# A change to a kernel

A Trainium2 kernel in raw Bass. Each change is traced through the code before it is run; then its result is given, and at the end why.

## The inputs

From the reference program:

~~~python
D_MODEL = 1024
BATCH = 1
SEQ = 512
DEPTH = 2
DEC_BATCH = 8
DEC_SEQ = 4
PAST_LEN = 256
PAGE_SIZE = 128
N_A = DEPTH // 2
N_B = DEPTH - N_A
RWKV_HEAD = 64
RWKV_H = D_MODEL // RWKV_HEAD
LORA_DECAY = 64
LORA_A = 64
LORA_V = 32
LORA_G = 160
GN_EPS = 64e-5
N_HEADS = 16
HEAD_DIM = 64
N_KV = 4
GROUP = N_HEADS // N_KV
CMP_STRIDE = 16
CMP_LEN = 2 * CMP_STRIDE
CMP_HID = 2 * HEAD_DIM
SEL_BLOCK = 64
N_SEL = 16
WINDOW = 512
Q_BLOCK = 64
QROW_BUDGET = 256
D_FF = 2816
RMS_EPS = 1e-6
NEG_INF = -1e30
FORCED_SCORE = 1e4
kernel_name = 'yoco_rwkv7_nsa_macaron_step'
RWKV_PARAMS = ('rw_mu', 'rw_w_rkv', 'rw_w0', 'rw_w1', 'rw_w2', 'rw_a0', 'rw_a1', 'rw_a2',
               'rw_g1', 'rw_g2', 'rw_k_k', 'rw_k_a', 'rw_r_k', 'rw_lnx_w', 'rw_lnx_b', 'rw_w_o')
~~~

The reference program's inputs, by name, type and shape:

~~~text
x_prompt: float32 [1, 512, 1024]
x_sample: float32 [8, 4, 1024]
cache_cs: float32 [20, 128, 4, 4, 64]
cache_win: float32 [8, 256, 2, 4, 64]
state_shift: float32 [1, 8, 1024]
state_wkv: float32 [1, 8, 16, 64, 64]
page_table: int32 [8, 2]
norm_g: float32 [2, 3, 1024]
ffn_w_in: float32 [2, 2, 1024, 5632]
ffn_w_out: float32 [2, 2, 2816, 1024]
rw_mu: float32 [1, 6, 1024]
rw_w_rkv: float32 [1, 3, 1024, 1024]
rw_w0: float32 [1, 1024]
rw_w1: float32 [1, 1024, 64]
rw_w2: float32 [1, 64, 1024]
rw_a0: float32 [1, 1024]
rw_a1: float32 [1, 1024, 64]
rw_a2: float32 [1, 64, 1024]
rw_g1: float32 [1, 1024, 160]
rw_g2: float32 [1, 160, 1024]
rw_k_k: float32 [1, 1024]
rw_k_a: float32 [1, 1024]
rw_r_k: float32 [1, 16, 64]
rw_lnx_w: float32 [1, 1024]
rw_lnx_b: float32 [1, 1024]
rw_w_o: float32 [1, 1024, 1024]
rw_v0: float32 [0, 1024]
rw_v1: float32 [0, 1024, 32]
rw_v2: float32 [0, 32, 1024]
kv_norm_g: float32 [1024]
kv_w: float32 [1024, 1536]
cmp_pos: float32 [2, 32, 64]
cmp_w1: float32 [2, 2048, 128]
cmp_w2: float32 [2, 128, 64]
b_w_in: float32 [1, 1024, 1072]
b_w_o: float32 [1, 1024, 1024]
final_g: float32 [1024]
~~~

## The kernel

This version passes the check below. Parts that the changes do not touch are left out, as marked.

~~~python
import math
from contextlib import ExitStack
import numpy as np
import concourse.bass as bass
from concourse import mybir
F32 = mybir.dt.float32
F32R = mybir.dt.float32r
I32 = mybir.dt.int32
ALU = mybir.AluOpType
ACT = mybir.ActivationFunctionType
AX = mybir.AxisListType.X
P = 128
D = 1024
DT = D // P
SEQ, DEC_B, DEC_T = 512, 8, 4
TOK = SEQ + DEC_B * DEC_T
HALF = TOK // 2
# ... lines 18 to 21 left out
NH, HD, NKV = 16, 64, 4
PAST, PAGE = 256, 128
# ... lines 24 to 28 left out
RMS_EPS, GN_EPS = 1e-6, 64e-5
# ... lines 30 to 43 left out
S_A, S_R, S_B, S_K, S_V, S_XR, S_XK = (i * SLOT for i in (1, 2, 3, 4, 5, 6, 7))
# ... lines 45 to 49 left out
CHB = S_XR
# ... lines 51 to 58 left out
ATAB = VTOK + 2560
# ... lines 60 to 82 left out
C_ID, C_ONE, C_BLK, C_HSEL, C_RESET = 0, 128, 256, 384, 512
C_MP = C_RESET + TOK
C_MD = C_MP + 9 * 64
C_I = C_MD + 5 * 32
C_SEQ = C_I + 64
C_PAR = C_SEQ + 8
(Q_G00, Q_G01, Q_G02, Q_G10, Q_G11, Q_G12, Q_KVN, Q_FIN, Q_MU, Q_W0, Q_A0, Q_KK, Q_KA, Q_RK, Q_LNW,
 Q_LNB) = (0, 1, 2, 3, 4, 5, 6, 7, 8, 14, 15, 16, 17, 18, 19, 20)
NPAR = 22
C_ALL = C_PAR + NPAR * 8
M_STRICT, M_INCL, M_LOW, M_UP = 0, 1, 2, 3
# ... lines 94 to 99 stand in the diff
def constants():
    c = np.zeros((P, C_ALL), np.float32)
    c[:, C_ID:C_ID + P] = np.eye(P)
    c[:, C_ONE:C_ONE + P] = 1.0
    same = (np.arange(P)[:, None] // HD) == (np.arange(P)[None, :] // HD)
    c[:, C_BLK:C_BLK + P] = same
    hs = np.zeros((P, DT, NH), np.float32)
    for ft in range(DT):
        hs[np.arange(P), ft, 2 * ft + np.arange(P) // HD] = 1.0
# ... lines 109 to 121 left out
    own = t // DEC_T == s // DEC_T
# ... lines 123 to 154 left out
class Steps:
    def __init__(self, engine, sem):
        self.engine, self.sem, self.n = engine, sem, 0
    def do(self, instruction):
        instruction.then_inc(self.sem, 1)
        self.n += 1
        return self.n
    def wait(self, n=None):
        self.engine.wait_ge(self.sem, self.n if n is None else n)
def program(nc, I, O):
    with ExitStack() as ctx:
        def sb(name, shape, dt=F32):
            return ctx.enter_context(nc.sbuf_tensor(name, shape, dt))
        def sem(name):
            return ctx.enter_context(nc.semaphore(name))
        base = -(-nc.sbuf_base // 32) * 32
# ... lines 171 to 177 stand in the diff
        hh, hl = split_at("hh", HH, FTA, TOK), split_at("hl", HL, FTA, TOK)
        wh, wl = split_at("wh", WH, 2, RAW), split_at("wl", WL, 2, RAW)
        const = sb("const", [P, C_ALL])
        sg = sb("sg", [P, 2, TOK])
        wc = sb("wc", [P, DT, 16])
        st = sb("st", [P, DT, HD])
        sm = sb("sm", [P, 2, 16])
        cbias = sb("cbias", [P, 4])
        ptab = sb("ptab", [1, DEC_B * NPG], I32)
        pst = ctx.enter_context(nc.psum_tensor("banks", [P, 8, 512], F32))
        def ar(off, *shape, p0=0, p1=P):
            n = 1
            for x in shape:
                n *= x
            v = arena[p0:p1, off:off + n]
            if len(shape) == 2:
                v = v.rearrange("p (a b) -> p a b", a=shape[0])
            elif len(shape) == 3:
                v = v.rearrange("p (a b c) -> p a b c", a=shape[0], b=shape[1])
            elif len(shape) == 4:
                v = v.rearrange("p (a b c d) -> p a b c d", a=shape[0], b=shape[1], c=shape[2])
            return v
# ... lines 200 to 203 left out
        blk = const[:, C_BLK:C_BLK + P]
        hsel = const[:, C_HSEL:C_HSEL + DT * NH].rearrange("p (f h) -> p f h", f=DT)
        reset = const[:, C_RESET:C_RESET + TOK]
        def par(q, ft):
            return const[:, C_PAR + q * 8 + ft:C_PAR + q * 8 + ft + 1]
        def halves(ap):
            return ap.rearrange("p (h c) -> p h c", h=2)
        def bank2(b):
            return pst[:, b:b + 2, 0:HALF]
# ... lines 213 to 215 left out
        t_a, t_r, t_b, t_k, t_v = (ar(x, DT, TOK) for x in (S_A, S_R, S_B, S_K, S_V))
        t_ar = ar(S_A, 2, DT, TOK)
        w_w1, w_a1, w_g1 = ar(LORA, DT, 64), ar(LORA + 512, DT, 64), ar(LORA + 1024, DT, 160)
        w_w2, w_a2 = ar(LORA + 2304, D, p1=64), ar(LORA + 3328, D, p1=64)
        gs = ar(GS, 2, TOK)
        shift0 = ar(SHIFT0, DT, DEC_B)
        w_g2a, w_g2b = ar(G2, D), ar(G2 + 1024, D, p1=32)
        expand = ar(G2 + 1024, D, p0=32, p1=48)
        bc = ar(BC, TOK, p0=32, p1=48)
        shifts = ar(BC + TOK, DT, 9)
        tmp = [ar(LORA + n * TOK, TOK) for n in range(8)]
# ... lines 227 to 233 stand in the diff
        kvT = ar(KV, 12, TOK)
        cmpT = ar(CMPT, 2, 2, CMPTOK)
        cw1 = ar(CW1, 2, 32, P)
        chid = ar(CSM, 4, 2, 160)
        cpos = ar(CSM + 1280, 2, 32, p1=64)
        cw2 = ar(CSM + 1344, 2, HD)
        cred = ar(CSM + 1472, 2, P, p1=64)
        ctmp = ar(CSM + 1728, 32, P, p1=64)
        kcmp = ar(TAIL, 2, 160)
        vcmp_p, vcmp_d = ar(TAIL + 320, 256, p1=32), ar(TAIL + 576, 256)
        v_slc, v_win, v_new = ar(VTOK, 4, 256), ar(VTOK + 1024, 4, 256), ar(VTOK + 2048, 2, 256, p1=32)
        kwin_c, kslc_c = ar(KWIN_C, DEC_B, 2, PAST), ar(KSLC_C, DEC_B * NPG, 2, PAGE)
        vslc_c, vwin_c = ar(VSLC_C, DEC_B * NPG, 256), ar(VWIN_C, DEC_B * NPG, 256)
# ... lines 247 to 264 left out
        oh_done, o_split, keys_kept, eps_set = sem("oh_done"), sem("o_split"), sem("keys_kept"), sem("eps_set")
# ... lines 266 to 275 left out
        temps_free, bonus_done, shifts_done, shift_out = (
            sem("temps_free"), sem("bonus_done"), sem("shifts_done"), sem("shift_out"))
        filled = [sem(f"buf{b}_filled") for b in range(4)]
# ... lines 279 to 288 stand in the diff
        cmp_mm, cmp_ev, win_out = sem("cmp_mm"), sem("cmp_ev"), sem("win_out")
        table_in, caches_in, vwin_in, att_in = sem("table_in"), sem("caches_in"), sem("vwin_in"), sem("att_in")
        vt_mm, vt_ev = sem("vt_mm"), sem("vt_ev")
# ... lines 292 to 300 left out
        g_p = sb("g_p", [P, 4, 48])
# ... lines 302 to 304 left out
        def _(sp):
# ... lines 306 to 329 left out
            for half in range(2):
                sp.dma_start(hT[:, 4 * half:4 * half + 4], I["x"][:, 4 * half:4 * half + 4])\
                    .then_inc(x_in[half], 16)
# ... lines 333 to 351 left out
            sp.wait_ge(win_out, 16 * (4 + DEC_B))
        @block.tensor
        def _(pe):
# ... lines 355 to 367 left out
            def times(bank, s, tile, ah, al, start, stop):
                w = slice(tile * P, (tile + 1) * P)
                for wt, a, first, last in ((wh, ah, start, False), (wh, al, False, False), (wl, ah, False, stop)):
                    for half in range(2):
                        ins = mm(pst[:, bank + half, 0:HALF], wt[:, s, w], a[:, half * HALF:(half + 1) * HALF],
# ... lines 373 to 407 left out
            def ffn(f, n):
                split_stage(f"inA{f}", xn_ready(n))
# ... lines 410 to 422 stand in the diff
                                              src[:, ft, half * HALF:(half + 1) * HALF],
                                              start=(ft == 0), stop=(ft == DT - 1))
                        last.then_inc(multiplied[s], 1)
            fills = [0, 0, 0, 0]
            def fill(b):
                if fills[b]:
                    pe.wait_ge(emptied[b], fills[b])
                fills[b] += 1
                return pst[:, 2 * b:2 * b + 2, :]
            def got(b):
                pe.wait_ge(emptied[b], fills[b])
# ... lines 434 to 530 left out
            for u in range(5):
# ... lines 532 to 557 left out
                if u < 4:
                    for q in range(2):
# ... lines 560 to 589 left out
                        last.then_inc(filled[0], 1)
# ... lines 591 to 600 left out
                        last.then_inc(filled[1], 1)
# ... lines 602 to 609 left out
                        last.then_inc(filled[2], 1)
                else:
                    pe.wait_ge(s0_in, 16)
# ... lines 613 to 617 left out
                    last.then_inc(filled[3], 1)
# ... lines 619 to 625 left out
                    last.then_inc(filled[1], 1)
# ... lines 627 to 630 left out
                    last.then_inc(filled[0], 1)
                    got(0)
                    buf = wide(fill(2))
# ... lines 634 to 637 left out
                    last.then_inc(filled[2], 1)
                    got(2)
                    buf = wide(fill(1))
                    for h in range(NH):
                        r, co = cols(h, 0, 32)
                        o = (h % 2) * 512 + (h // 2) * 64
                        f = slice(64 * (h % 2), 64 * (h % 2) + 64)
# ... lines 645 to 676 stand in the diff
                                      start=True, stop=True)
                        else:
                            mm(buf[:, half, 0:HALF], w_g2a[:, ft * P:(ft + 1) * P], gs[:, 0, t],
                               start=True, stop=False)
# ... lines 681 to 689 stand in the diff
            pe.wait_ge(xn_done, 2)
            project("kv", xn)
            for b in (0, 1):
                pe.wait_ge(taken[b], STAGES["kv"][0] + 3)
            pe.wait_ge(kv_done, 1)
            pe.wait_ge(cache_cmp_in, 16 * DEC_B * NPG)
# ... lines 696 to 818 left out
            def sample_values(u):
# ... lines 820 to 824 left out
                for x in range(2):
# ... lines 826 to 837 left out
                    mm(both(out), v_new[:, 0, c], both(pt[0:32, 5, :]), start=False, stop=False,
                       skip_group_check=True)
                    last = mm(both(out), v_new[:, 1, c], both(pt[0:32, 6, :]), start=False, stop=True,
                              skip_group_check=True)
# ... lines 842 to 863 left out
        def _(act):
# ... lines 865 to 882 left out
            def squares(name, n, tiles):
                k0 = STAGES[name][0]
                def finish(i, s):
                    act.wait_ge(taken[s], i + k0 + 1)
                    for m in range(tiles):
# ... lines 888 to 890 left out
                        act.activation(sg[:, x, :], hT[:, bass.ds(t, 1), :].rearrange("p o c -> p (o c)"),
                                       ACT.Square).then_inc(sq_done, 1)
# ... lines 893 to 899 stand in the diff
                        act.wait_ge(xr_done, splits * DT + ft + 1)
                        act.activation(xh[:, ft, :], xr[:, ft, :], ACT.Copy).then_inc(xh_done, 1)
            def ffn(f, n, following=None):
                def hidden(name, before):
                    k0 = STAGES[name][0]
                    def finish(i, s):
                        act.wait_ge(multiplied[s], i + k0 + 1)
                        act.wait_ge(hid_done[s], i + before)
                        act.activation(halves(sg[:, s, :]), bank2(4 * s), ACT.Silu).then_inc(gate_done[s], 1)
                        act.wait_ge(taken[s], i + k0 + 1)
                        act.activation(hh[:, bass.ds(2 * i + s, 1), :].rearrange("p o c -> p (o c)"),
                                       sg[:, s, :], ACT.Copy).then_inc(hid_hi[s], 1)
# ... lines 912 to 921 left out
            seen = [0, 0, 0, 0]
            def empty(b):
                seen[b] += 1
                act.wait_ge(filled[b], seen[b])
                return pst[:, 2 * b:2 * b + 2, :]
            def skip(*bs):
# ... lines 928 to 934 stand in the diff
                act.wait_ge(acc_step, ft)
                act.activation(sg[:, ft % 2, :], hT[:, ft, :], ACT.Square).then_inc(sq_done, 1)
# ... lines 937 to 940 left out
            for n, (fn, out) in enumerate(((ACT.Tanh, sg[0:64, 0, :]), (ACT.Copy, sg[0:64, 1, :]),
# ... lines 942 to 946 left out
                act.activation(halves(out), pst[0:m, 2 * n:2 * n + 2, 0:HALF], fn).then_inc(lora_act, 1)
# ... lines 948 to 956 left out
            for n in range(2 * pairs):
                s = n % 2
                act.wait_ge(multiplied[s], k0 + n // 2 + 1)
                for m in range(2):
                    ins = act.activation(halves(t_v[:, 2 * n + m, :]), bank2(4 * s + 2 * m), ACT.Copy)
                ins.then_inc(taken[s], 1)
            k0 = STAGES["rk"][0]
            for m in range(DT):
# ... lines 965 to 971 left out
                act.activation(EX, KP, ACT.Exp, scale=-DECAY).then_inc(exps_done, 1)
                act.wait_ge(multiplied[s], k0 + m // 2 + 1)
                act.activation(halves(KR), bank2(2), ACT.Copy)
                act.activation(halves(RR), bank2(0), ACT.Copy).then_inc(taken[s], 1)
                act.wait_ge(kkmax_done, m + 1)
                act.activation(SQ, SQ, ACT.Sqrt).then_inc(kkroot_done, 1)
            act.wait_ge(bonus_mm, DT)
            act.activation(halves(bc), pst[32:48, 6:8, 0:HALF], ACT.Copy).then_inc(bonus_done, 1)
# ... lines 980 to 982 left out
            for u in range(5):
                n = P if u < 4 else 32
                levels = LEVELS_P if u < 4 else LEVELS_D
                for b, dst in ((0, V_), (1, B_), (2, K_)):
                    act.activation(dst[0:n], flat(empty(b)[0:n]), ACT.Copy).then_inc(emptied[b], 1)
                skip(3, 0, 1, 2, 3)
                for x in range(len(levels)):
                    if u < 4:
                        act.activation(PP, flat(empty(0)), ACT.Copy).then_inc(emptied[0], 1)
                    else:
                        src = flat(empty(0)[0:32]).rearrange("p (a c) -> p a c", a=NH)[:, :, 0:32]
# ... lines 994 to 996 left out
                if u < 4:
                    for q in range(2):
                        r = slice(64 * q, 64 * q + 64)
                        act.activation(PP[r], flat(empty(3)[r]), ACT.Copy).then_inc(emptied[3], 1)
                        act.activation(UU[r], flat(empty(0)[r]), ACT.Copy).then_inc(emptied[0], 1)
                        t0 = u * P + 64 * q
                        buf = empty(1)
                        for p in range(2):
                            f = slice(64 * p, 64 * p + 64)
                            ins = act.activation(t_r[f, :, t0:t0 + 64],
                                                 buf[f, p, :].rearrange("p (f t) -> p f t", f=DT), ACT.Copy)
                        ins.then_inc(emptied[1], 1)
                        skip(2)
                else:
                    act.activation(PP[0:32], flat(empty(3)[0:32]), ACT.Copy).then_inc(emptied[3], 1)
                    buf = empty(1)
                    for p in range(2):
                        f = slice(64 * p, 64 * p + 64)
                        ins = act.activation(y0[f].rearrange("p f x t -> p (f x t)"), buf[f, p, :], ACT.Copy)
                    ins.then_inc(emptied[1], 1)
                    skip(0)
                    act.activation(UU[0:32], flat(empty(2)[0:32]), ACT.Copy).then_inc(emptied[2], 1)
                    skip(1)
# ... lines 1020 to 1032 stand in the diff
            ffn(1, 3)
            norm(3, None)
            k0, pairs, _ = STAGES["kv"]
            for n in range(2 * pairs):
                s = n % 2
                act.wait_ge(multiplied[s], k0 + n // 2 + 1)
                for m in range(2):
                    ins = act.activation(halves(kvT[:, 2 * n + m, :]), bank2(4 * s + 2 * m), ACT.Copy)
                ins.then_inc(taken[s], 1)
# ... lines 1042 to 1049 left out
            for kv in range(2):
                act.wait_ge(cmp_mm, 2 + kv)
                for p in range(2):
                    act.activation(chid[:, 2 * kv + p, :, 0:NBLK],
                                   pst[:, 2 * kv + p, 0:2 * NBLK].rearrange("p (x n) -> p x n", x=2),
                                   ACT.Gelu_apprx_tanh, bias=cbias[:, kv:kv + 1]).then_inc(cmp_ev, 1)
# ... lines 1056 to 1060 left out
            for n in range(10):
                act.wait_ge(vt_mm, n + 1)
                b = n % 4
                if n < 8:
                    dst, m = (v_slc, v_win)[n // 4][:, n % 4, :], P
                else:
                    dst, m = v_new[:, n - 8, :], 32
                act.activation(dst, pst[0:m, b, 0:256], ACT.Copy).then_inc(vt_ev, 1)
            act.wait_ge(kv_out, 16)
            split("inA2", 0, 0)
            for ft in range(DT):
                act.wait_ge(acc_step, EV * 4 + ft)
                act.activation(sg[:, ft % 2, :], hT[:, ft, :], ACT.Square).then_inc(sq_done, 1)
# ... lines 1074 to 1077 left out
            for n in range(2 * pairs):
# ... lines 1079 to 1082 left out
                for m in range(2):
                    ins = act.activation(halves(qT[:, 2 * n + m, :]), bank2(4 * s + 2 * m), ACT.Copy,
                                         scale=HD ** -0.5)
                ins.then_inc(taken[s], 1)
            act.wait_ge(gate_mm, 1)
            act.activation(halves(gT), pst[0:48, 0:2, 0:HALF], ACT.Sigmoid).then_inc(gate_sig, 1)
# ... lines 1089 to 1095 left out
            def exps(e):
# ... lines 1097 to 1099 left out
                for n, c in enumerate((slice(1024, 1024 + NCMP), slice(0, nk), slice(512, 512 + nk))):
                    ins = act.activation(s[:, c], s[:, c], ACT.Exp, bias=sm[:, x, 4 + n:5 + n],
# ... lines 1102 to 1115 left out
            for u in range(4):
# ... lines 1117 to 1119 left out
                for n, c in enumerate((slice(0, 128), slice(128, 416), slice(416, 704))):
                    ins = act.activation(s[:, c], s[:, c], ACT.Exp, bias=sm[:, x, 4 + n:5 + n],
# ... lines 1122 to 1141 left out
        def _(dve):
            own = Steps(dve, dve_step)
            do = own.do
# ... lines 1145 to 1170 left out
            def norm(n, q, splits=None, last=False):
                dve.wait_ge(root_done, n + 1)
                do(dve.reciprocal(sg[:, 1, :], sg[:, 0, :]))
                own.wait()
# ... lines 1175 to 1178 left out
                dst = xn if splits is None else xr
                for ft in range(DT):
                    ins = dve.scalar_tensor_tensor(out=dst[:, ft, :], in0=hT[:, ft, :], scalar=par(q, ft),
                                                   in1=sg[:, 1, :], op0=ALU.mult, op1=ALU.mult)
                    if last:
                        ins.then_inc(y_done, 1)
                    elif splits is not None:
                        ins.then_inc(xr_done, 1)
# ... lines 1187 to 1190 left out
                elif not last:
                    ins.then_inc(xn_done, 1)
# ... lines 1193 to 1209 left out
            def add(name, tiles, factor, n=None):
                k0 = STAGES[name][0]
                def finish(i, s):
                    dve.wait_ge(multiplied[s], i + (k0 + 1))
                    for m in range(tiles):
                        dst = hT[:, bass.ds((2 * i + s) * tiles + m, 1), :]\
                            .rearrange("p o (h c) -> p (o h) c", h=2)
                        ins = dve.scalar_tensor_tensor(out=dst, in0=bank2(4 * s + 2 * m), scalar=factor,
                                                       in1=dst, op0=ALU.mult, op1=ALU.add)
                    ins.then_inc(taken[s], 1)
# ... lines 1220 to 1223 left out
            seen = [0, 0, 0, 0]
            def empty(b):
                seen[b] += 1
                dve.wait_ge(filled[b], seen[b])
                return pst[:, 2 * b:2 * b + 2, :]
            def skip(*bs):
# ... lines 1230 to 1236 stand in the diff
            for ft in range(DT):
                sum_square(0, ft, ft % 2)
            split("inA0", 0, 0)
# ... lines 1240 to 1246 left out
            do(dve.tensor_tensor(xx[:, :, 1:SEQ], xn[:, :, 0:SEQ - 1], xn[:, :, 1:SEQ], ALU.subtract))
            do(dve.tensor_scalar(xx[:, :, 0:1], xn[:, :, 0:1], -1.0, None, ALU.mult))
            do(dve.tensor_tensor(dx[:, :, :, 1:DEC_T], dv[:, :, :, 0:DEC_T - 1], dv[:, :, :, 1:DEC_T], ALU.subtract))
# ... lines 1250 to 1252 left out
            own.wait()
            for c, dst in ((3, xs_w), (4, xs_a), (5, xs_g), (0, xs_r), (1, xs_k), (2, xs_v)):
                for ft in range(DT):
                    ins = dve.scalar_tensor_tensor(out=dst[:, ft, :], in0=xx[:, ft, :], scalar=par(Q_MU + c, ft),
                                                   in1=xn[:, ft, :], op0=ALU.mult, op1=ALU.add)
                ins.then_inc(xs_done, 1)
# ... lines 1259 to 1265 left out
            for m in range(DT):
# ... lines 1267 to 1277 left out
                own.wait()
                dve.tensor_tensor(SQ, KK_, KK_, ALU.mult).then_inc(kksq_done, 1)
                dve.wait_ge(kksum_done, m + 1)
                dve.tensor_scalar(halves(SQ), bank2(4), 1e-24, None, ALU.max).then_inc(kkmax_done, 1)
# ... lines 1282 to 1284 left out
                own.wait()
# ... lines 1286 to 1290 left out
                own.wait()
                do(dve.tensor_tensor(KK_, KK_, SQ, ALU.mult))
                own.wait()
# ... lines 1294 to 1300 left out
                dve.tensor_tensor(t_k[:, m, :], KP, EN, ALU.mult).then_inc(temps_free, 1)
# ... lines 1302 to 1309 left out
            for u in range(5):
# ... lines 1311 to 1320 left out
                dve.wait_ge(emptied[3], seen[3])
                do(dve.tensor_tensor(by_head(XT[0:n], c), by_head(ABT[0:n], c), mask(M_UP), ALU.mult))
                own.wait()
                dve.tensor_tensor(by_head(X_[0:n], c), by_head(X_[0:n], c), eye, ALU.add).then_inc(emptied[0], 1)
                dve.tensor_tensor(by_head(XT[0:n], c), by_head(XT[0:n], c), eye, ALU.add).then_inc(xt_ready, 1)
# ... lines 1326 to 1328 left out
                dve.wait_ge(emptied[0], seen[0])
                dve.wait_ge(xt_ready, u + 1)
                for x in range(len(levels)):
# ... lines 1332 to 1339 left out
                    if x < len(levels) - 1:
                        dve.wait_ge(emptied[1], seen[1])
                        dve.wait_ge(emptied[2], seen[2])
                if u < 4:
                    for q in range(2):
# ... lines 1345 to 1347 left out
                        dve.tensor_tensor(st[:], st[:], buf, ALU.add).then_inc(emptied[2], 1)
                        dve.wait_ge(emptied[2], seen[2])
                        w = wc[:, :, 2 * u + q:2 * u + q + 1].to_broadcast([P, DT, HD])
                        dve.tensor_tensor(st[:], st[:], w, ALU.mult).then_inc(st_ready, 1)
                        st_ready_n[0] += 1
                else:
                    skip(3)
                    dve.wait_ge(emptied[3], seen[3])
                    skip(1)
                    buf = flat(empty(0)[0:32]).rearrange("p (f k i) -> p k f i", f=DT, k=2)
                    pp = PP[0:32].rearrange("p (k f i) -> p k f i", k=2, f=DT)
                    for k in range(2):
# ... lines 1360 to 1365 stand in the diff
                        f = slice(64 * p, 64 * p + 64)
                        src = buf[f, p, :].rearrange("p (f t) -> p f t", f=DT)[:, :, 0:32]
# ... lines 1368 to 1373 stand in the diff
                        dve.wait_ge(emptied[b], seen[b])
                        w = wc[:, ft, 8:16].unsqueeze(2).to_broadcast([P, DEC_B, HD])
# ... lines 1376 to 1407 stand in the diff
            finish = add("wo", 2, 1.0, 2)
            with dve.Fori(0, STAGES["wo"][1]) as i:
# ... lines 1410 to 1412 left out
            dve.wait_ge(wkv_out, 32)
# ... lines 1414 to 1416 left out
            for kv in range(2):
                dve.wait_ge(cprod, kv + 1)
                dve.tensor_reduce(cred[:, kv, :], ctmp.rearrange("p s c -> p c s"), AX, ALU.add)\
# ... lines 1420 to 1435 left out
            own.wait()
            g0 = g_p[:, 0, :].rearrange("p (h c) -> p h c", c=3)[:, :, 0]
            dve.wait_ge(att_in, 16)
            dve.tensor_scalar(g0, g0, cbias[:, 2:3], None, ALU.mult).then_inc(gates_done, 1)
# ... lines 1440 to 1443 left out
            for x in range(2):
                for p in range(2):
                    f = slice(64 * p, 64 * p + 64)
                    src = qT[f, 4 * x:4 * x + 4, SEQ:TOK].rearrange("p g (b t) -> p g b t", t=DEC_T)
                    dst = qbd[f, x].rearrange("p b (x k g t) -> p x k g b t", x=2, k=2, g=4)[:, x, p]
                    for g in range(4):
                        ins = dve.tensor_copy(dst[:, g], src[:, g])
                    ins.then_inc(qbd_done, 1)
            E = 2 * DT * 4
            def bias_max(e):
# ... lines 1454 to 1461 left out
                for n, (c, bank, c0, w, t) in enumerate((
                        (1024, 4, 0, NCMP, 512 + qt * NCMP), (0, 2 * (e % 2), 0, nk, (3 - qt) * P),
                        (512, 2 * (e % 2) + 1, 0, nk, (3 - qt) * P))):
                    dve.tensor_tensor_reduce(s[:, c:c + w], pst[:, bank, c0:c0 + w], dh[:, t:t + w], 1.0, -3e38,
                                             ALU.add, ALU.max, sm[:, x, n:n + 1]).then_inc(score_taken, 1)
                dve.wait_ge(score_taken, 3 * e + 3)
                dve.tensor_scalar(sm[:, x, 4:7], sm[:, x, 0:3], -1.0, None, ALU.mult).then_inc(negmax, 1)
            def scale(e):
# ... lines 1470 to 1478 left out
                for n, c in ((1, slice(0, nk)), (2, slice(512, 512 + nk)), (0, slice(1024, 1024 + NCMP))):
                    ins = dve.tensor_scalar(s[:, c], s[:, c], sm[:, x, 8 + n:9 + n], None, ALU.mult)
# ... lines 1481 to 1494 left out
            for u in range(4):
# ... lines 1496 to 1518 left out
                own.wait()
                for n, c in enumerate((slice(0, 128), slice(128, 416), slice(416, 704))):
                    ins = dve.tensor_scalar(s[:, c], s[:, c], sm[:, x, 8 + n:9 + n], None, ALU.mult)
                ins.then_inc(p_ready, 1)
# ... lines 1523 to 1526 left out
            for x in range(2):
                for p in range(2):
                    f = slice(64 * p, 64 * p + 64)
                    src = pst[f, 4, :].rearrange("p (b x k g t) -> p x k g b t", b=DEC_B, x=2, k=2, g=4)[:, x, p]
                    dst = oT[f, 4 * x:4 * x + 4, SEQ:TOK].rearrange("p g (b t) -> p g b t", t=DEC_T)
                    for g in range(4):
                        ins = dve.tensor_copy(dst[:, g], src[:, g])
                    ins.then_inc(o_taken, 1)
# ... lines 1535 to 1545 left out
        def _(pool):
            own = Steps(pool, pool_step)
            pool.dma_start(const[:, 0:C_PAR], I["const"]).then_inc(const_in, 16)
            pool.dma_start(const[:, C_PAR:C_PAR + 21 * 8], I["params"]).then_inc(const_in, 16)
            for dst, src in ((w_w1, "w1"), (w_a1, "a1"), (w_g1, "g1"), (w_w2, "w2"), (w_a2, "a2"),
                             (shift0, "shift0")):
                pool.dma_start(dst, I[src]).then_inc(lora_in, 16)
# ... lines 1553 to 1562 left out
            for u in range(5):
                c, n, levels = (64, P, LEVELS_P) if u < 4 else (32, 32, LEVELS_D)
                if u == 4:
                    pool.wait_ge(filled[3], 4 * u + 2)
                    pool.dma_start(s0T, I["s_wkv"]).then_inc(s0_in, 16)
                for x in range(len(levels)):
                    pool.wait_ge(emptied[3], 4 * u + 1)
                    if u or x:
                        pool.wait_ge(filled[0], 9 * u + 2 + x if x else 9 * u - 2)
                    o = (C_MP if u < 4 else C_MD) + (M_UP + 1 + x) * c
                    m = const[0:n, o:o + c].unsqueeze(1).to_broadcast([n, NH, c])
                    al = AL[0:n].rearrange("p (a c) -> p a c", a=NH)[:, :, 0:c]
                    ab = ABT[0:n].rearrange("p (a c) -> p a c", a=NH)[:, :, 0:c]
# ... lines 1576 to 1594 stand in the diff
            pool.wait_ge(multiplied[0], k)
            pool.wait_ge(multiplied[1], k)
            pool.wait_ge(shift_out, 16)
# ... lines 1598 to 1605 left out
            with pool.Fori(0, DEC_B * NPG) as i:
                page = pool.value_load(ptab[0:1, bass.ds(i, 1)], min_val=0, max_val=I["pages"].shape[0] - 1)
                src = I["pages"][bass.ds(page, 1), :, 0:512].rearrange("o p (a t) -> p (o a) t", a=4)
                dst = cmpT.rearrange("p a b c -> p (a b) c")[:, :, bass.ds(SEQ + i * PAGE, PAGE)]
                pool.dma_start(dst, src).then_inc(cache_cmp_in, 16)
            pool.memset(chid[:, :, :, NBLK:NBLK + 1], 0.0).then_inc(chid_zero, 1)
            pool.wait_ge(cw_in, 64)
            for kv in range(2):
                if kv:
                    pool.wait_ge(cred_done, kv)
                pool.tensor_tensor(ctmp, cw1[0:64, kv], cpos[:, kv, :].unsqueeze(2).to_broadcast([64, 32, P]),
                                   ALU.mult).then_inc(cprod, 1)
# ... lines 1618 to 1635 left out
            pool.memset(sg[:].rearrange("p a b -> p (a b)")[:, 0:1024], 0.0).then_inc(qbd_zero, 1)
            pool.wait_ge(att_in, 32)
            def bias(hh):
                if hh >= 2:
                    pool.wait_ge(score_taken, 12 * (hh - 1))
                dst = ar(ATAB + T_DH + 640 * (hh % 2), 640)
# ... lines 1642 to 1678 left out
def kernel(**inputs):
# ... lines 1680 to 1685 left out
    const, expand, att, valid = constants()
# ... lines 1687 to 1722 left out
    in_map, I, O = {}, {}, {}
    for name, v in arrays.items():
        v = np.ascontiguousarray(v)
        in_map[f"in_{name}"] = v
        I[name] = nc.dram_tensor(f"in_{name}", v.shape, mybir.dt.from_np(v.dtype), kind="ExternalInput").ap()
    I["scratch"] = nc.dram_tensor("scratch", (DEC_B * DEC_T, 48), F32, kind="Internal").ap()
# ... lines 1729 to 1745 left out
~~~

## The check

Each version is built for the chip and then run in the instruction-level simulator with its race detector on. The run must end, and the outputs must be finite and agree with the reference within bounds. A version can fail by a data race, a semaphore race, a deadlock, NaN or inf, wrong values, a read of memory that it has not written, or a refusal by the build. The simulator fills memory that was never written with NaN and refuses most reads of bytes that still belong to an earlier tile.

## Change 1, to the kernel above

~~~diff
--- before.py
+++ after.py
@@ -94,6 +94,7 @@
 T_D0, T_DC, T_DH, T_DD = 0, 512, 640, 640 + 1280
 T_PT2 = T_DD + 1024
 LEVELS_P, LEVELS_D = (2, 4, 8, 16, 32), (2,)
+FILLS23 = (40, 19)
 def head_of(i, par):
     return (2 * (i // 4) + par) * 4 + i % 4
 SLOPES = [float(np.exp2(np.float32(-8.0 * (h + 1) / NH))) for h in range(NH)]
@@ -171,7 +172,7 @@
         arena = sb("arena", [P, ARENA])
         raw = sb("raw", [P, 2, RAW])
         acc = sb("acc", [P, TOK])
-        eps = sb("eps", [P, 1])
+        eps = sb("eps", [P, 2])
         def split_at(name, off, *shape):
             return nc.alloc_sbuf_tensor_at(name, [P, *shape], F32R, offset=base + 4 * off)
         xh, xl = split_at("xh", XH, DT, TOK), split_at("xl", XL, DT, TOK)
@@ -227,7 +228,7 @@
         EP, EN, EX, KR, KK_, SQ, KP, RR = tmp
         cb = [ar(CHB + n * 1024, 1024) for n in range(12)]
         V_, B_, K_, ABT, AKT, RBT, RKT, X_, XT, PP, AL, UU = cb
-        um = ar(CHB + 7 * 1024, 2, 2, 512, p1=32)
+        um = [ar(CHB + 7 * 1024, 2, 2, 512, p1=32), ar(CHB + 9 * 1024, 2, 2, 512, p1=32)]
         s0T = ar(S_B, DT, DEC_B, HD)
         y0 = ar(S_K, DT, 2, 32)
         kslc, kwin = ar(KEYS, 2, TOK), ar(KEYS + 2 * TOK, 2, TOK)
@@ -279,10 +280,10 @@
         emptied = [sem(f"buf{b}_emptied") for b in range(4)]
         pe_order = sem("pe_order")
         al_ready, xt_ready, st_ready = sem("al_ready"), sem("xt_ready"), sem("st_ready")
-        s0_in, um_ready, um_used, wkv_ready, wkv_out = (
-            sem("s0_in"), sem("um_ready"), sem("um_used"), sem("wkv_ready"), sem("wkv_out"))
+        s0_in, um_u_ready, um_v_ready, wkv_ready, wkv_out = (
+            sem("s0_in"), sem("um_u_ready"), sem("um_v_ready"), sem("wkv_ready"), sem("wkv_out"))
         dve_step, act_step, pool_step = sem("dve_step"), sem("act_step"), sem("pool_step")
-        gn_sq, gn_root = sem("gn_sq"), sem("gn_root")
+        gn_sq = sem("gn_sq")
         expand_in, chid_zero = sem("expand_in"), sem("chid_zero")
         kv_done, kv_out, cache_cmp_in, cw_in, cprod, cred_done = (
             sem("kv_done"), sem("kv_out"), sem("cache_cmp_in"), sem("cw_in"), sem("cprod"), sem("cred_done"))
@@ -410,13 +411,15 @@
                 out_stage(f"outA{f}", FTA, f * FT // 2)
                 split_stage(f"inB{f}")
                 out_stage(f"outB{f}", FTB, f * FT // 2 + FTA // 2)
-            def project(name, src):
+            def project(name, src, ready=None):
                 k0, pairs, _ = STAGES[name]
                 with pe.Fori(k0, k0 + pairs) as k:
                     for s in range(2):
                         take(s, k)
                         for m in range(2):
                             for ft in range(DT):
+                                if ready and s == 0 and m == 0:
+                                    ready(ft)
                                 w = raw[:, s, (m * DT + ft) * P:(m * DT + ft + 1) * P]
                                 for half in range(2):
                                     last = mm(pst[:, 4 * s + 2 * m + half, 0:HALF], w,
@@ -645,32 +648,34 @@
                         mm(buf[f, o:o + 32], UU[r, o:o + 64], RBT[r, co], start=True, stop=False)
                         last = mm(buf[f, o:o + 32], V_[r, h * 64:h * 64 + 64], RKT[r, co], start=False, stop=True)
                     last.then_inc(filled[1], 1)
+                    got(1)
                     for ft in range(DT):
+                        buf = fill(ft % 2)
+                        for half in range(2):
+                            t = slice(half * HALF, (half + 1) * HALF)
+                            last = mm(buf[:, half, 0:HALF], blk, t_r[:, ft, t], start=True, stop=True)
+                        last.then_inc(filled[ft % 2], 1)
                         b = 2 + ft % 2
-                        pe.wait_ge(um_ready, ft + 1)
+                        pe.wait_ge(um_u_ready, ft + 1)
+                        pe.wait_ge(um_v_ready, ft + 1)
                         buf = fill(b)
-                        for p in range(2):
-                            h = 2 * ft + p
-                            f = slice(64 * p, 64 * p + 64)
-                            mm(buf[f, 0, :], B_[0:32, h * 64:h * 64 + 64], um[:, p, 0, :], start=True, stop=False)
-                            last = mm(buf[f, 0, :], K_[0:32, h * 64:h * 64 + 64], um[:, p, 1, :],
-                                      start=False, stop=True)
+                        for n, src in enumerate((B_, K_)):
+                            for p in range(2):
+                                h = 2 * ft + p
+                                f = slice(64 * p, 64 * p + 64)
+                                last = mm(buf[f, 0, :], src[0:32, h * 64:h * 64 + 64], um[ft % 2][:, p, n, :],
+                                          start=(n == 0), stop=(n == 1), skip_group_check=True)
                         last.then_inc(filled[b], 1)
             pe.wait_ge(expand_in, 16)
-            for step in range(4):
+            for step in range(1, 4):
                 for ft in range(DT):
                     b = ft % 4
-                    if step == 0 and ft == 0:
-                        for x in range(4):
-                            got(x)
                     if step == 1:
                         pe.wait_ge(gn_sq, ft + 1)
                     buf = fill(b)
                     for half in range(2):
                         t = slice(half * HALF, (half + 1) * HALF)
-                        if step == 0:
-                            last = mm(buf[:, half, 0:HALF], blk, t_r[:, ft, t], start=True, stop=True)
-                        elif step == 1:
+                        if step == 1:
                             last = mm(buf[:, half, 0:HALF], blk, t_a[:, ft, t], start=True, stop=True)
                         elif step == 2:
                             last = mm(buf[:, half, 0:HALF], expand[:, ft * P:(ft + 1) * P], bc[:, t],
@@ -681,9 +686,12 @@
                             last = mm(buf[:, half, 0:HALF], w_g2b[:, ft * P:(ft + 1) * P], gs[0:32, 1, t],
                                       start=False, stop=True)
                     last.then_inc(filled[b], 1)
-            for x in range(4):
-                got(x)
-            project("wo", t_r)
+            def gated(ft):
+                if ft == 0:
+                    got(0)
+                    got(1)
+                pe.wait_ge(emptied[ft % 4], fills[ft % 4] - 1 + ft // 4)
+            project("wo", t_r, gated)
             norm(2)
             ffn(1, 1)
             norm(3)
@@ -893,7 +901,7 @@
                 return finish
             def norm(n, splits):
                 act.wait_ge(sum_done, n + 1)
-                act.activation(halves(sg[:, 0, :]), bank2(0), ACT.Sqrt, bias=eps[:], scale=1.0 / D)\
+                act.activation(halves(sg[:, 0, :]), bank2(0), ACT.Sqrt, bias=eps[:, 0:1], scale=1.0 / D)\
                    .then_inc(root_done, 1)
                 if splits is not None:
                     for ft in range(DT):
@@ -928,7 +936,7 @@
                 for b in bs:
                     seen[b] += 1
             act.wait_ge(const_in, 32)
-            act.wait_ge(eps_set, 1)
+            act.wait_ge(eps_set, 2)
             for ft in range(DT):
                 if ft % 4 == 0:
                     act.wait_ge(x_in[ft // 4], 16)
@@ -1020,13 +1028,13 @@
                     for ft in range(DT):
                         skip(2 + ft % 2)
             for ft in range(DT):
-                skip(ft % 4)
-                act.wait_ge(emptied[ft % 4], seen[ft % 4])
+                skip(ft % 2)
+                act.wait_ge(emptied[ft % 2], seen[ft % 2])
                 act.activation(t_a[:, ft, :], t_r[:, ft, :], ACT.Square).then_inc(gn_sq, 1)
             for ft in range(DT):
-                skip(ft % 4)
-                act.wait_ge(emptied[ft % 4], seen[ft % 4])
-                act.activation(t_k[:, ft, :], t_k[:, ft, :], ACT.Sqrt).then_inc(gn_root, 1)
+                b = ft % 4
+                act.activation(halves(t_k[:, ft, :]), empty(b)[:, :, 0:HALF], ACT.Sqrt, bias=eps[:, 1:2],
+                               scale=1.0 / HD).then_inc(emptied[b], 1)
             plain("wo", squares("wo", 2, 2))
             split("inA1", 0, 0)
             norm(2, 1)
@@ -1230,7 +1238,8 @@
                 for b in bs:
                     seen[b] += 1
             dve.wait_ge(const_in, 32)
-            dve.memset(eps[:], RMS_EPS).then_inc(eps_set, 1)
+            dve.memset(eps[:, 0:1], RMS_EPS).then_inc(eps_set, 1)
+            dve.memset(eps[:, 1:2], GN_EPS).then_inc(eps_set, 1)
             clear(0)
             do(dve.tensor_scalar(const[:, C_PAR + 21 * 8:C_PAR + 22 * 8],
                                  const[:, C_PAR + Q_KA * 8:C_PAR + Q_KA * 8 + 8], -1.0, 1.0, ALU.mult, ALU.add))
@@ -1360,6 +1369,21 @@
                         ins = dve.tensor_tensor(pp[:, k], pp[:, k], buf[:, k], ALU.add)
                     ins.then_inc(emptied[0], 1)
                     skip(2)
+                    def build_v(ft):
+                        if ft >= DT:
+                            return
+                        if ft >= 2:
+                            dve.wait_ge(filled[2 + ft % 2], FILLS23[ft % 2] + ft // 2)
+                        seq = const[0:32, C_SEQ:C_SEQ + DEC_B].unsqueeze(2).to_broadcast([32, DEC_B, HD])
+                        for p in range(2):
+                            h = 2 * ft + p
+                            ins = dve.tensor_tensor(
+                                um[ft % 2][:, p, 1, :].rearrange("p (b i) -> p b i", b=DEC_B),
+                                V_[0:32, h * 64:h * 64 + 64].unsqueeze(1).to_broadcast([32, DEC_B, HD]), seq,
+                                ALU.mult)
+                        ins.then_inc(um_v_ready, 1)
+                    dve.wait_ge(emptied[2], FILLS23[0])
+                    build_v(0)
                     dve.wait_ge(emptied[1], seen[1])
                     buf = empty(1)
                     for p in range(2):
@@ -1368,6 +1392,13 @@
                         ins = dve.tensor_tensor(t_r[f, :, SEQ:TOK], src, y0[f, :, 1, :], ALU.add)
                     ins.then_inc(emptied[1], 1)
                     for ft in range(DT):
+                        buf = empty(ft % 2)[:, :, 0:HALF]
+                        if ft == 0:
+                            dve.wait_ge(emptied[1], seen[1] - 1)
+                        dve.scalar_tensor_tensor(out=halves(t_r[:, ft, :]), in0=buf, scalar=-1.0 / HD,
+                                                 in1=halves(t_r[:, ft, :]), op0=ALU.mult, op1=ALU.add)\
+                           .then_inc(emptied[ft % 2], 1)
+                        build_v(ft + 1)
                         b = 2 + ft % 2
                         buf = empty(b)[:, 0, :].rearrange("p (b i) -> p b i", b=DEC_B)
                         dve.tensor_tensor(s0T[:, ft], s0T[:, ft], buf, ALU.add).then_inc(emptied[b], 1)
@@ -1376,32 +1407,22 @@
                         dve.tensor_tensor(s0T[:, ft], s0T[:, ft], w, ALU.mult).then_inc(wkv_ready, 1)
             first_seen = list(seen)
             for ft in range(DT):
-                buf = empty(ft % 4)[:, :, 0:HALF]
-                dve.scalar_tensor_tensor(out=halves(t_r[:, ft, :]), in0=buf, scalar=-1.0 / HD,
-                                         in1=halves(t_r[:, ft, :]), op0=ALU.mult, op1=ALU.add)\
-                   .then_inc(emptied[ft % 4], 1)
-            for ft in range(DT):
-                buf = empty(ft % 4)[:, :, 0:HALF]
-                dve.tensor_scalar(halves(t_k[:, ft, :]), buf, 1.0 / HD, GN_EPS, ALU.mult, ALU.add)\
-                   .then_inc(emptied[ft % 4], 1)
-            for ft in range(DT):
-                dve.wait_ge(gn_root, ft + 1)
+                skip(ft % 4)
+                dve.wait_ge(emptied[ft % 4], seen[ft % 4])
                 do(dve.reciprocal(t_k[:, ft, :], t_k[:, ft, :]))
-                dve.wait_ge(emptied[ft % 4], first_seen[ft % 4] + 1 + ft // 4)
                 own.wait()
-                do(dve.tensor_tensor(t_r[:, ft, :], t_r[:, ft, :], t_k[:, ft, :], ALU.mult))
-                own.wait()
-                do(dve.tensor_scalar(t_r[:, ft, :], t_r[:, ft, :], par(Q_LNW, ft), par(Q_LNB, ft),
-                                     ALU.mult, ALU.add))
+                do(dve.scalar_tensor_tensor(out=t_r[:, ft, :], in0=t_r[:, ft, :], scalar=par(Q_LNW, ft),
+                                            in1=t_k[:, ft, :], op0=ALU.mult, op1=ALU.mult))
             for ft in range(DT):
                 buf = empty(ft % 4)[:, :, 0:HALF]
                 do(dve.tensor_tensor(halves(t_a[:, ft, :]), halves(t_v[:, ft, :]), buf, ALU.mult))
                 own.wait()
-                dve.tensor_tensor(t_r[:, ft, :], t_r[:, ft, :], t_a[:, ft, :], ALU.add)\
+                dve.scalar_tensor_tensor(out=t_r[:, ft, :], in0=t_r[:, ft, :], scalar=par(Q_LNB, ft),
+                                         in1=t_a[:, ft, :], op0=ALU.add, op1=ALU.add)\
                    .then_inc(emptied[ft % 4], 1)
             for ft in range(DT):
                 buf = empty(ft % 4)[:, :, 0:HALF]
-                dve.wait_ge(emptied[ft % 4], first_seen[ft % 4] + 5 + ft // 4)
+                dve.wait_ge(emptied[ft % 4], first_seen[ft % 4] + 3 + ft // 4)
                 dve.tensor_tensor(halves(t_r[:, ft, :]), halves(t_r[:, ft, :]), buf, ALU.mult)\
                    .then_inc(emptied[ft % 4], 1)
             clear(2)
@@ -1576,19 +1597,17 @@
                     pool.tensor_tensor(al, ab, m, ALU.mult).then_inc(al_ready, 1)
             pool.wait_ge(st_ready, 9)
             pool.dma_start(O["p_wkv"], st[:]).then_inc(wkv_out, 16)
-            pool.wait_ge(emptied[2], 40)
+            pool.wait_ge(emptied[2], FILLS23[0])
+            seq = const[0:32, C_SEQ:C_SEQ + DEC_B].unsqueeze(2).to_broadcast([32, DEC_B, HD])
             for ft in range(DT):
-                if ft:
-                    f = ft - 1
-                    pool.wait_ge(filled[2 + f % 2], (20 if f % 2 else 41) + f // 2)
+                if ft >= 2:
+                    pool.wait_ge(filled[2 + ft % 2], FILLS23[ft % 2] + ft // 2)
                 for p in range(2):
-                    h, o = 2 * ft + p, p * 512 + ft * 64
-                    seq = const[0:32, C_SEQ:C_SEQ + DEC_B].unsqueeze(2).to_broadcast([32, DEC_B, HD])
-                    for n, src in enumerate((UU[0:32, o:o + 64], V_[0:32, h * 64:h * 64 + 64])):
-                        dst = um[:, p, n, :].rearrange("p (b i) -> p b i", b=DEC_B)
-                        own.do(pool.tensor_tensor(dst, src.unsqueeze(1).to_broadcast([32, DEC_B, HD]), seq, ALU.mult))
-                own.wait()
-                pool.sem_inc(um_ready, 1)
+                    o = p * 512 + ft * 64
+                    ins = pool.tensor_tensor(um[ft % 2][:, p, 0, :].rearrange("p (b i) -> p b i", b=DEC_B),
+                                             UU[0:32, o:o + 64].unsqueeze(1).to_broadcast([32, DEC_B, HD]), seq,
+                                             ALU.mult)
+                ins.then_inc(um_u_ready, 1)
             pool.wait_ge(wkv_ready, DT)
             pool.dma_start(O["s_wkv"], s0T).then_inc(wkv_out, 16)
             k = end_of("wo")
~~~

### Trace

1. Inventory, in diff order.
- `FILLS23 = (40, 19)` is a new constant. `eps` grows to [P, 2].
- `um` becomes two buffers, at CHB+7*1024 and CHB+9*1024.
- `um_ready`, `um_used` and `gn_root` go; `um_u_ready` and `um_v_ready` come.
- PE `project` gains a `ready` callback. The mean matmuls (old step 0) move into the decode state loop, on buffers 0 and 1. State matmuls are interleaved over p. The old `got` sweep becomes `gated`.
- ACT: `eps[:, 0:1]`, `eps_set` 2, skips on ft%2, and Sqrt straight from PSUM into `t_k`.
- DVE: second memset, `build_v`, centring moved into the state loop, fused GN arithmetic, offset 5 becomes 3.
- Pool builds only the U half of `um`.

2. Do 40 and 19 match the real fills? Visible consumers give buffer 2 in a prompt unit: K_ copy 1, one in `skip(3,0,1,2,3)`, five levels, two q steps, so 9, and 36 over four units. Unit 4 adds K_, the skipped fill, one level and UU: 40. Buffer 3: two skips plus two q steps make 4, so 16, plus two and the PP fill: 19. The removed pool waits (41 and 20 for the first state fills) agree.

3. Bytes under `um`. Each buffer is 2*2*512 = 2048 words. um[0] covers X_ and XT (indices 7, 8); um[1] covers PP and AL (9, 10), stopping before UU (11). Is anyone still reading PP or AL? PE computes U into buffer 2 after `got(0)`; ACT copies it with `act.activation(UU[0:32], ...).then_inc(emptied[2], 1)`, the 40th. Pool and DVE both wait `emptied[2]` at 40 before their first write. PE's following fill reads UU, RBT, V_ and RKT; state fills read B_, K_ and um. Nothing live is overwritten, and V_ was copied earlier on ACT's FIFO, before that same increment.

4. Reuse of `um`. ft=0 and 1 need no further wait. ft=2 waits `filled[2]` at 41, the state fill of ft=0. ft=3 waits `filled[3]` at 20, that of ft=1. ft=7 waits `filled[3]` at 22, the third state fill there, ft=5. Both writers use this rule, on disjoint halves n=0 and n=1. PE waits both ready semaphores at ft+1, and U meets B_ while V meets K_, as before.

5. Can the interleaved loops deadlock? At ft=0 PE does `got(1)`, fills buffer 0 with the mean, waits both um semaphores at 1, then fills buffer 2. DVE has already run `build_v(0)`, adds the decode output, takes the mean, runs `build_v(1)`, then takes state 0. At ft=2 DVE calls `build_v(3)`, needing `filled[3]` at 20, the already issued state of ft=1. At ft=7 `build_v(8)` returns. PE never needs a V half that DVE builds after the current state. The cycle does not close.

6. Is `t_r` complete for the mean? `got(1)` follows the y fill, whose release is DVE's `t_r[f, :, SEQ:TOK]` add. ACT's prompt copies were released through `emptied[1]` earlier. For DVE's own read, `dve.wait_ge(emptied[1], seen[1] - 1)` looks one short and proves nothing about the add. But `empty(0)` waits on `filled[0]`, raised by a matmul that followed `got(1)`, so completion is established through PE. The suspicious constant is redundant. The in-place write follows PE's read by the same `filled`.

7. PSUM. Interleaving opens two groups in one bank: p=0 on partitions 0-63 and p=1 on 64-127. The Trainium skill's PSUM page says a starting matmul clears bits only over the quadrants it writes, so p=1's start leaves p=0's bits. Both use rows 0-31, so no two row tiles meet. `skip_group_check=True` is already accepted by `mm` in `sample_values`. The body of `mm` is left out.

8. ACT. After the skips, its counts on 0 and 1 rise by four each, matching the mean fills, and `emptied[ft%2]` at that count means `t_r[:, ft]` is centred. Old `t_a` readers finished before the mean fills. PE step 1 waits `gn_sq`, and `fill(b)` waits for release by DVE at ft=0..3 and by ACT's Sqrt at ft=4..7. The Sqrt reads x/64 + GN_EPS; ACT may read PSUM and take a [P, 1] bias. Both memsets are covered by `eps_set` 2. y0 lies in `t_k[:, 0]`; DVE read it before releasing buffer 1, earlier in this chain.

9. DVE normalisation. `skip(ft % 4)` and the wait on `emptied` mean ACT's root is in `t_k`. Reciprocal, `own.wait()`, then t_r * lnw * t_k. The earlier centring is complete through ACT's square and PE. Next, t_a = v*bonus: PE's step 1 reads of `t_a` ended before ACT's release. The following `own.wait()` covers every earlier `do`, the scaled `t_r` included. Then (t_r + lnb) + t_a. Algebra equals the old form. Two-input operands all start at partition 0.

10. Final counts. After `first_seen`, buffer releases are +1,+2 (root, ACT), +3,+4 (bonus), +5,+6 (gate). The gate for ft waits +3+ft//4, exactly its bonus write; ft=7 gives +4. Correct.

11. `gated`. With F the final count, ft=0..3 waits F-1 and ft=4..7 waits F, which are the gate writes of those tiles. Before the first write to banks 0-3, `got(0)` and `got(1)` free both buffers. Banks 4-7 are written only at s=1, after ft=6 and 7 waited F on buffers 2 and 3. On later Fori trips the waits are already met. m=1 and s=1 read all of `t_r` after all eight waits.

12. Pool's U writes: `ins.then_inc(um_u_ready, 1)` is attached to the second op only. GpSimd is FIFO per core, and each core covers its own partitions; completion needs all eight cores, each having finished p=0 first. The order holds.

13. Space grows by one word in `eps`. Left-out SP and pool lines could wait on changed counts of `emptied`; total fills become +2 on buffers 0 and 1 and -2 on 2 and 3. Nothing printed does so.

14. Weighing. No printed line yields a race, a stall or a wrong value. The riskiest new access is DVE and Pool writing um[1] over PP and AL, closed by the wait for `emptied[2]` at `FILLS23[0]`. Next is DVE's read of `t_r` after its own add, closed by `got(1)` ahead of the mean fills. Residual doubt sits with `mm` and unseen waits. The forecast is that the version should pass.

Verdict before the run: it passes the check (chance of passing: 86 in 100).

### Result

The version passed the check.

## Why change 1 passed

A near version failed with a semaphore race:

~~~text
SemaphoreRace: DVE (I-15253) increments semaphore 165:um_ready from 3 to 4 and is not ordered after PE (I-6327)'s wait for it >= 2, which can be met by Pool (I-17632) (incremented it to 2) and also by this update: on hardware the wait may pass after either.
~~~

From that version to this one (the hunks that bear on the fault; 2 others are left out):

~~~diff
--- before.py
+++ after.py
@@ -281,8 +281,8 @@
         pe_order = sem("pe_order")
         al_ready, xt_ready, st_ready = sem("al_ready"), sem("xt_ready"), sem("st_ready")
-        s0_in, um_ready, um_used, wkv_ready, wkv_out = (
-            sem("s0_in"), sem("um_ready"), sem("um_used"), sem("wkv_ready"), sem("wkv_out"))
+        s0_in, um_u_ready, um_v_ready, wkv_ready, wkv_out = (
+            sem("s0_in"), sem("um_u_ready"), sem("um_v_ready"), sem("wkv_ready"), sem("wkv_out"))
         dve_step, act_step, pool_step = sem("dve_step"), sem("act_step"), sem("pool_step")
-        gn_sq, gn_root = sem("gn_sq"), sem("gn_root")
+        gn_sq = sem("gn_sq")
         expand_in, chid_zero = sem("expand_in"), sem("chid_zero")
         kv_done, kv_out, cache_cmp_in, cw_in, cprod, cred_done = (
@@ -657,5 +657,6 @@
                         last.then_inc(filled[ft % 2], 1)
                         b = 2 + ft % 2
-                        pe.wait_ge(um_ready, 2 * ft + 2)
+                        pe.wait_ge(um_u_ready, ft + 1)
+                        pe.wait_ge(um_v_ready, ft + 1)
                         buf = fill(b)
                         for n, src in enumerate((B_, K_)):
@@ -1376,5 +1382,5 @@
                                 V_[0:32, h * 64:h * 64 + 64].unsqueeze(1).to_broadcast([32, DEC_B, HD]), seq,
                                 ALU.mult)
-                        ins.then_inc(um_ready, 1)
+                        ins.then_inc(um_v_ready, 1)
                     dve.wait_ge(emptied[2], FILLS23[0])
                     build_v(0)
@@ -1602,5 +1608,5 @@
                                              UU[0:32, o:o + 64].unsqueeze(1).to_broadcast([32, DEC_B, HD]), seq,
                                              ALU.mult)
-                ins.then_inc(um_ready, 1)
+                ins.then_inc(um_u_ready, 1)
             pool.wait_ge(wkv_ready, DT)
             pool.dma_start(O["s_wkv"], s0T).then_inc(wkv_out, 16)
~~~

The place most easily broken is the hand-over of `um`, which now has two writers. DVE fills the V half in `build_v` and Pool fills the U half, and PE multiplies both. In this version `pe.wait_ge(um_u_ready, ft + 1)` counts only Pool and `pe.wait_ge(um_v_ready, ft + 1)` counts only DVE. Each engine raises its own semaphore in ft order, so each value names one half.

The near version raised a single `um_ready` from both engines and waited for `2 * ft + 2`. At ft=0 PE waits for 2, meant as one increment from each. But neither engine needs a state fill before its builds for ft=0 and 1. DVE can reach `build_v(1)` once the first mean fill is done, and PE issues that fill before its wait. So two DVE increments can make 2 while the U half is unwritten.

The message names this wait: Pool brought the count to 2, and DVE's step from 3 to 4 is not ordered after PE's wait. The rule, that a wait must not be satisfiable by different unordered increments, comes from the message. On a chip PE could multiply an unfinished half; that was not run.

The trace in hindsight. The forecast was right. Step 4 came nearest to the deciding point: it records that PE waits both ready semaphores at ft+1. It does not say why one shared count would fail, and step 14 ranks the reuse of PP and AL as the riskiest access instead. Recounted: 9 fills of buffer 2 per prompt unit give 36, plus 4 is 40; 4 of buffer 3 give 16, plus 3 is 19. Steps 2, 7 and 13 lean on left-out lines: the level loop, `mm` and unseen waits. The simulator pass settles for it that no unseen wait broke on the changed fill counts and that the interleaved groups are accepted.

To carry over. When a change splits one producer's work between two engines, check that each wait can be met only by the increments it means; where neither producer is ordered against the other, a shared count that different increments of theirs can bring to the waited value does not show which half is ready.
